# A change to a kernel

A Trainium2 kernel in Tile. Each change is traced through the code before it is run; then its result is given, and at the end why.

## The inputs

From the reference program:

~~~python
D_MODEL = 2048
BATCH = 1
SEQ = 256
DEPTH = 2
NORM_EPS = 1e-6
MIX_WIDTH = D_MODEL
CONV_CH = MIX_WIDTH // 2
CONV_K = 3
GLA_HEADS = 4
GLA_DV = (MIX_WIDTH // 2) // GLA_HEADS
GLA_DK = GLA_DV // 2
GLA_GATE_RANK = 16
GLA_GATE_TEMP = 16.0
GLA_CHUNK = 64
ATTN_HEADS = 16
ATTN_HEAD_DIM = D_MODEL // ATTN_HEADS
DILATED_GROUPS = ((128, 1), (512, 4), (2048, 16))
ATTN_BLOCK = 128
D_FF = 4 * D_MODEL
N_EVEN = (DEPTH + 1) // 2
N_ODD = DEPTH // 2
IN_SIZES = (CONV_CH, CONV_CH, CONV_CH, GLA_HEADS * GLA_DK, GLA_HEADS * GLA_DK,
            GLA_HEADS * GLA_DV, GLA_HEADS * GLA_DV, GLA_GATE_RANK)
IN_OFFSETS = tuple(int(v) for v in np.cumsum(IN_SIZES)[:-1])
IN_COLS = sum(IN_SIZES)
kernel_name = "hybrid_conv_gla_dilated_trunk"
_first_inputs = setup_inputs
_narrow_inputs = setup_inputs
~~~

The reference program's inputs, by name, type and shape:

~~~text
x: float32 [1, 256, 2048]
norm_mix_g: float32 [2, 2048]
norm_mlp_g: float32 [2, 2048]
final_norm_g: float32 [2048]
hyb_w_in: float32 [1, 2048, 6160]
conv_w: float32 [1, 3, 1024]
gla_w_gate2: float32 [1, 16, 512]
gla_b_gate: float32 [1, 512]
gla_norm_g: float32 [1, 256]
hyb_w_out: float32 [1, 2048, 2048]
attn_w_qkv: float32 [1, 2048, 6144]
attn_w_o: float32 [1, 2048, 2048]
mlp_w1: float32 [2, 2048, 8192]
mlp_w2: float32 [2, 8192, 2048]
~~~

## The kernel

This version passes the check below.

~~~python
import math
from collections import deque
from contextlib import ExitStack
import numpy as np
import concourse.bass as bass
import concourse.tile as tile
from concourse import mybir
from concourse._compat import with_exitstack
F32 = mybir.dt.float32
F32R = mybir.dt.float32r
U8 = mybir.dt.uint8
AF = mybir.ActivationFunctionType
OP = mybir.AluOpType
AX = mybir.AxisListType
P = 128
T = 256
D = 2048
NK = D // P
HEADS = 16
DH = 128
GH = 4
DK = 128
DV = 256
CONV = 1024
DFF = 8192
NCHUNK = 4
EPS = 1e-6
C_MIX0, C_MLP0, C_MIX1, C_MLP1, C_FIN = 0, 16, 32, 48, 64
C_CONV = 80
C_GLA = 104
N_VEC = 106
class Group:
    def __init__(self, src, first, n, kind, rhs, evac, korder=None):
        self.src, self.first, self.n, self.kind = src, first, n, kind
        self.rhs, self.evac, self.korder = rhs, evac, korder
        self.ps = {}
@with_exitstack
def trunk_kernel(ctx: ExitStack, tc, xin, vecs, w_in, w_gate, w_gate2, w_out, w_qkv, w_o, w1, w2, w2f,
                 cmat, dlmat, masks, out):
    nc = tc.nc
    pe, dve, act, pool = nc.tensor, nc.vector, nc.scalar, nc.gpsimd
    PSUM = bass.MemoryType.PSUM
    small = ctx.enter_context(tc.tile_pool(name="small", bufs=1))
    const = ctx.enter_context(tc.tile_pool(name="const", bufs=1))
    wts = ctx.enter_context(tc.tile_pool(name="wts", bufs=1))
    tmp = ctx.enter_context(tc.tile_pool(name="tmp", bufs=2))
    psum = ctx.enter_context(tc.tile_pool(name="psum", bufs=8, space=PSUM))
    ctx.enter_context(tc.manual_schedule())
    RAW, WB, LA, WARM = 4, 5, 4, 5
    def bank(name):
        return psum.tile([P, 512], F32, tag="ps", name=name)
    vec = small.tile([P, N_VEC], F32, name="vec")
    cm = small.tile([P, 2, P], F32, name="cm")
    ident, cums = cm[:, 0, :], cm[:, 1, :]
    ones = small.tile([P, 1], F32, name="ones")
    small.tile([P, 88], F32, name="fill")
    wts.tile([P, 16], F32, name="fill2")
    x = const.tile([P, NK, T], F32, name="x")
    gpool = tc.alloc_tile_pool(name="gla", bufs=1)
    msk = gpool.tile([P, 8, P], U8, name="msk")
    wg2 = gpool.tile([P, 512], F32, name="wg2")
    ap_ = {}
    def end_gla():
        while bg:
            advance()
        gpool.release()
        ap_["p"] = ctx.enter_context(tc.tile_pool(name="att", bufs=2, reuse_waits="tile"))
        ap_["dl"] = ap_["p"].tile([P, 2, 384], F32, bufs=1, name="dl")
        act.dma_start(ap_["dl"], dlmat)
    act.dma_start(vec, vecs)
    dve.memset(ones, 1.0)
    act.activation(tmp.tile([P, 8], F32, tag="rv", name="first")[:, :1], ones, AF.Copy)
    busy = tmp.tile([P, T], F32, tag="sqp", bufs=1, name="busy")
    pool.memset(busy, 0.0)
    p = bank("warm")
    for _ in range(WARM):
        pe.matmul(p[:, :T], lhsT=busy[:, :P], rhs=busy, start=True, stop=True)
    steps = []
    def add(g):
        for i in range(g.n):
            steps.append((g, i))
    raws, his, los = {}, {}, {}
    def parts(s):
        return (slice(0, 512), slice(512, 1024)) if s == 0 else (slice(0, 1024),)
    def load(s):
        g, i = steps[s]
        raws[s] = wts.tile([P, 1024], F32, tag="raw", bufs=RAW, name=f"raw{s}")
        for c in parts(s):
            nc.sync.dma_start(raws[s][:, c], g.src[g.first + i, :, c])
    def split_high(s):
        his[s] = wts.tile([P, 1024], F32R, tag="wh", bufs=WB, name=f"wh{s}")
        for c in parts(s):
            act.activation(his[s][:, c], raws[s][:, c], AF.Copy)
    def split_low(s):
        r = raws.pop(s)
        los[s] = wts.tile([P, 1024], F32R, tag="wl", bufs=WB, name=f"wl{s}")
        for c in parts(s):
            dve.tensor_tensor(los[s][:, c], r[:, c], his[s][:, c].bitcast(F32), op=OP.subtract)
    def mm(out_, lhsT, rhs, start, stop):
        pe.matmul(out_, lhsT=lhsT, rhs=rhs, start=start, stop=stop, skip_group_check=True)
    def three(p, wh, wl, rhs, start, stop):
        hi, lo = rhs[:, :T], rhs[:, T:]
        mm(p, wh, hi, start, False)
        mm(p, wh, lo, False, False)
        mm(p, wl, hi, False, stop)
    def part_of(g, j):
        return g.ps[j // 2][:, (j % 2) * T:(j % 2 + 1) * T]
    def sub_a(g, i, j, wh, wl):
        if j // 2 not in g.ps:
            g.ps[j // 2] = bank(f"acc{j // 2}")
        p = part_of(g, j)
        for kk in range(2):
            n = 2 * i + kk
            c = slice(kk * 512 + j * P, kk * 512 + (j + 1) * P)
            three(p, wh[:, c], wl[:, c], g.rhs(n), n == 0 and j % 2 == 0, n == 15)
    def sub_b(g, i, j, wh, wl):
        tt, kk = divmod(j, 2)
        if tt not in g.ps:
            g.ps[tt] = bank(f"accv{tt}")
        p = g.ps[tt]
        n = 2 * i + kk
        a = g.rhs(n)
        hi, lo = a[:, tt * P:(tt + 1) * P], a[:, T + tt * P:T + (tt + 1) * P]
        c = slice(kk * 512, (kk + 1) * 512)
        mm(p, hi, wh[:, c], n == 0, False)
        mm(p, lo, wh[:, c], False, False)
        mm(p, hi, wl[:, c], False, n == 15)
    def sub_g(g, i, j, wh, wl):
        if 0 not in g.ps:
            g.ps[0] = bank("accg")
        p = g.ps[0]
        for kk in range(2 * j, 2 * j + 2):
            n = 8 * i + kk
            c = slice(kk * P, (kk + 1) * P)
            three(p[:, :T], wh[:, c], wl[:, c], g.rhs(n), n == 0, n == 15)
    bg = []
    clock = [0]
    def advance():
        clock[0] += 1
        for item in bg:
            if item[1] <= clock[0]:
                wait = next(item[0], None)
                if wait is None:
                    bg.remove(item)
                else:
                    item[1] = clock[0] + wait
                return
    def spawn(gen, after=1):
        bg.append([gen, clock[0] + after])
    xs = {}
    def scale_split(k, col):
        t = const.tile([P, 2 * T], F32R, tag=f"xs{k}", name=f"xs{k}")
        g_ = vec[:, col + k:col + k + 1]
        act.activation(t[:, :T], x[:, k, :], AF.Copy, scale=g_)
        dve.scalar_tensor_tensor(t[:, T:], x[:, k, :], g_, t[:, :T].bitcast(F32),
                                 op0=OP.mult, op1=OP.subtract)
        xs[k] = t
    ssq = {}
    def square_sum(k, first=0):
        if k == first:
            ssq["a"] = const.tile([P, T], F32, tag="ssq", bufs=2, name="ssq")
            act.activation(ssq["a"], x[:, k, :], AF.Square)
            ssq["all"] = [ssq["a"]]
        else:
            sq = tmp.tile([P, T], F32, tag="sq", name="sq")
            act.activation(sq, x[:, k, :], AF.Square)
            dve.tensor_tensor(ssq["a"], ssq["a"], sq, op=OP.add)
    def square_sum_pool(k):
        if k == 0:
            ssq["p"] = const.tile([P, T], F32, tag="ssq", bufs=2, name="ssqp")
            pool.tensor_tensor(ssq["p"], x[:, k, :], x[:, k, :], op=OP.mult)
        else:
            sq = tmp.tile([P, T], F32, tag="sqp", bufs=1, name="sqp")
            pool.tensor_tensor(sq, x[:, k, :], x[:, k, :], op=OP.mult)
            pool.tensor_tensor(ssq["p"], ssq["p"], sq, op=OP.add)
    R = {}
    def rsqrt_cols(dst, src, scale, n):
        v = tmp.tile([P, 8], F32, tag="rv", name="rv")[:, :n]
        a = tmp.tile([P, 8], F32, tag="ra", name="ra")[:, :n]
        dve.tensor_scalar(v, src, scale, EPS, op0=OP.mult, op1=OP.add)
        act.activation(a, v, AF.Sqrt)
        dve.reciprocal(dst, a)
        dve.tensor_tensor(a, dst, dst, op=OP.mult)
        dve.tensor_tensor(a, a, v, op=OP.mult)
        dve.tensor_scalar(a, a, -0.5, 1.5, op0=OP.mult, op1=OP.add)
        dve.tensor_tensor(dst, dst, a, op=OP.mult)
    def norm_factor(last=False):
        p = bank("pss")
        for tt in range(2):
            for a in ssq["all"]:
                mm(p[:, tt:tt + 1], a[:, tt * P:(tt + 1) * P], ones, a is ssq["all"][0],
                   a is ssq["all"][-1])
        yield 1
        c = R["c"] = small.tile([P, 2], F32, tag="rc", bufs=2, name="rc")
        rsqrt_cols(c, p[:, :2], 1.0 / D, 2)
        yield 7
        p = bank("prb")
        for tt in range(2):
            pe.matmul(p[:, tt * P:(tt + 1) * P], lhsT=c[:, tt:tt + 1].to_broadcast([P, P]),
                      rhs=ident, start=True, stop=True)
        R["ps"] = p
        if last:
            return
        yield 1
        b = R["b"] = const.tile([P, T], F32, tag="rb", bufs=2, name="rb")
        act.activation(b, p[:, :T], AF.Copy)
        b2 = R["b2"] = const.tile([P, T], F32, tag="rb2", bufs=2, name="rb2")
        dve.tensor_tensor(b2, b, b, op=OP.mult)
        yield 1
    def grab(p, tag="u", bufs=4):
        u = tmp.tile([P, T], F32, tag=tag, bufs=bufs, name=tag)
        act.activation(u, p, AF.Copy)
        return u
    def split_into(t, v):
        act.activation(t[:, :T], v, AF.Copy)
        dve.tensor_tensor(t[:, T:], v, t[:, :T].bitcast(F32), op=OP.subtract)
    later = deque()
    def flush():
        while later:
            later.popleft()()
    def residual(k, p, col=None, last=False, mlp=False):
        if mlp:
            t = tmp.tile([P, T], F32, tag="t", bufs=3, name="t")
            dve.tensor_tensor(t, p, R["b2"], op=OP.mult)
            p = t
        dve.tensor_tensor(x[:, k, :], x[:, k, :], p, op=OP.add)
        if col is not None:
            def rest():
                if last:
                    if k == 0:
                        fp = ctx.enter_context(
                            tc.tile_pool(name="fin", bufs=1, reuse_waits="tile"))
                        xf["x"] = fp.tile([P, NK, T], F32, name="xf")
                    if k == NK - 1:
                        sq = tmp.tile([P, T], F32, tag="sq", name="sq")
                        act.activation(sq, x[:, k, :], AF.Square)
                        ssq["all"].append(sq)
                    else:
                        square_sum(k)
                    act.activation(xf["x"][:, k, :], x[:, k, :], AF.Copy,
                                   scale=vec[:, col + k:col + k + 1])
                else:
                    scale_split(k, col)
                    square_sum(k)
                if k == NK - 1 and not last:
                    spawn(norm_factor(), 15)
            later.append(rest)
    ys = {}
    def y_tile(k):
        ys[k] = const.tile([P, 2 * T], F32R, tag=f"ys{k}", name=f"ys{k}")
        return ys[k]
    gl = {"ended": 0}
    def evac_qk(pair):
        def f(j, p):
            if j == 0:
                gl["q", pair] = gpool.tile([P, 2, T], F32, tag="gq", bufs=2, name="gq")
                gl["k", pair] = gpool.tile([P, 2, T], F32, tag="gk", bufs=2, name="gk")
            u = grab(p) if pair == 0 else p
            def rest():
                if j < 2:
                    dve.scalar_tensor_tensor(gl["q", pair][:, j, :], u, DK ** -0.5, R["b"],
                                             op0=OP.mult, op1=OP.mult)
                else:
                    dve.tensor_tensor(gl["k", pair][:, j - 2, :], u, R["b"], op=OP.mult)
            if pair == 0:
                spawn(after_norm(rest))
            else:
                rest()
        return f
    def after_norm(f):
        while "b" not in R:
            yield 1
        f()
        yield 1
    def evac_v(store, i):
        def f(tt, p):
            if tt == 0:
                store[i] = (ap_["p"] if ap_ else gpool).tile([P, 2, 512], F32, tag="v", bufs=2, name="v")
            act.activation(store[i][:, tt, :], p, AF.Copy, scale=R["c"][:, tt:tt + 1])
        return f
    def evac_glow(j, p):
        t = grab(p, "sq", 2)
        ga = gl["ga"] = gpool.tile([32, T], F32, tag="ga", bufs=1, name="ga")
        dve.memset(ga, 1.0)
        def rest():
            dve.tensor_tensor(ga[:16, :], t[:16, :], R["b"][:16, :], op=OP.mult)
            spawn(gates(), 12)
        spawn(after_norm(rest), 2)
    def gates():
        la = gl["la"] = gpool.tile([P, 2, 512], F32, tag="la", bufs=1, name="la")
        ps = [bank("pz") for _ in range(2)]
        for tt in range(2):
            pe.matmul(ps[tt], lhsT=gl["ga"][:17, tt * P:(tt + 1) * P], rhs=wg2[:17, :],
                      start=True, stop=True)
        yield 3
        for tt in range(2):
            act.activation(la[:, tt, :], ps[tt], AF.Abs)
        act.activation(la, la, AF.Exp, scale=-1.0)
        act.activation(la, la, AF.Ln, bias=1.0)
        yield 1
        for tt in range(2):
            dve.scalar_tensor_tensor(la[:, tt, :], ps[tt], 0.0, la[:, tt, :], op0=OP.min,
                                     op1=OP.subtract)
        yield 1
    def gla_pair(pair):
        while gl["ended"] < pair:
            yield 1
        q, k = gl["q", pair], gl["k", pair]
        la = gl["la"]
        p = bank("pg")
        for h in range(2):
            for tt in range(2):
                c = (2 * pair + h) * P
                pe.matmul(p[:, h * T + tt * P:h * T + (tt + 1) * P], lhsT=la[:, tt, c:c + P],
                          rhs=cums, start=True, stop=True)
        yield 2
        G = gpool.tile([P, 2, T], F32, tag="G", name="G")
        act.activation(G.rearrange("p h t -> p (h t)"), p, AF.Copy)
        yield 2
        gs = gpool.tile([P, 2, 1], F32, tag="gs", name="gs")
        dve.tensor_tensor(gs, G[:, :, 63:64], G[:, :, 127:128], op=OP.add)
        AT = gpool.tile([P, 4, P], F32, tag="AT", name="AT")
        dve.memset(AT, 0.0)
        off = gpool.tile([P, 2, P], F32, tag="off", name="off")
        E, W, PS = {}, {}, {}
        def halves(t, b):
            v = t.rearrange("p h (n s b) -> p (h n) s b", s=2, b=b)
            return v[:, :, 0, :], v[:, :, 1, :]
        def expo(lv):
            b = 1 << lv
            e = E[lv] = gpool.tile([P, 2, T], F32, tag="E", bufs=2, name="E")
            if b <= 64:
                g0, g1 = halves(G, b)
                e0, e1 = halves(e, b)
                mid = g0[:, :, b - 1:b].to_broadcast([P, T // b, b])
                dve.tensor_tensor(e0, mid, g0, op=OP.subtract)
                if b < 64:
                    dve.tensor_tensor(e1, g1, mid, op=OP.subtract)
                else:
                    dve.tensor_copy(e1, g1)
        def exp(lv):
            e = E[lv]
            if lv < 7:
                act.activation(e, e, AF.Exp)
                return
            act.activation(e[:, :, 128:192], G[:, :, 128:192], AF.Exp)
            for h in range(2):
                g_, e_ = G[:, h, :], e[:, h, :]
                act.activation(e_[:, :64], g_[:, :64], AF.Exp, scale=-1.0, bias=gs[:, h, :])
                act.activation(e_[:, 64:128], g_[:, 64:128], AF.Exp, scale=-1.0,
                               bias=g_[:, 127:128])
                act.activation(e_[:, 192:], g_[:, 192:], AF.Exp, bias=g_[:, 191:192])
        def weigh(lv):
            b = 1 << lv
            w = W[lv] = gpool.tile([P, 2, T], F32, tag="W", bufs=2, name="W")
            e = E.pop(lv)
            for s, src in ((0, k), (1, q)):
                dve.tensor_tensor(halves(w, b)[s], halves(e, b)[s], halves(src, b)[s], op=OP.mult)
        def score(lv):
            p = PS[lv] = bank("psc")
            for h in range(2):
                if lv == 7:
                    w = W[lv]
                    pe.matmul(p[:, h * P:(h + 1) * P], lhsT=w[:, h, :P], rhs=w[:, h, P:],
                              start=True, stop=True)
                else:
                    for tt in range(2):
                        c = slice(tt * P, (tt + 1) * P)
                        l, r = (k, q) if lv < 0 else (W[lv], W[lv])
                        pe.matmul(p[:, (2 * h + tt) * P:(2 * h + tt + 1) * P], lhsT=l[:, h, c],
                                  rhs=r[:, h, c], start=True, stop=True)
        def merge(lv):
            p = PS.pop(lv)
            W.pop(lv, None)
            if lv == 7:
                act.activation(off.rearrange("p h t -> p (h t)"), p[:, :T], AF.Copy)
            else:
                m = msk[:, lv + 1, :].unsqueeze(1).to_broadcast([P, 4, P])
                dve.copy_predicated(AT, m, p.rearrange("p (b t) -> p b t", b=4))
        for st in range(9):
            if st < 8:
                expo(st)
                yield 2
                exp(st)
            yield 2 if st < 8 else 6
            score(st - 1)
            yield 1
            if st < 8:
                weigh(st)
            yield 2
            merge(st - 1)
            yield 1
        if pair == 0:
            r = gl["r"].rearrange("p n t -> p (n t)")
            act.activation(r, r, AF.Silu)
        yield 3
        v = gl["v"][pair]
        for h in range(2):
            po = bank("po")
            for dvt in range(2):
                c = slice(h * DV + dvt * P, h * DV + (dvt + 1) * P)
                o_ = po[:, dvt * T:(dvt + 1) * T]
                mm(o_[:, :P], v[:, 0, c], AT[:, 2 * h, :], True, True)
                mm(o_[:, P:], v[:, 0, c], off[:, h, :], True, False)
                mm(o_[:, P:], v[:, 1, c], AT[:, 2 * h + 1, :], False, True)
                yield 1
            sq = gpool.tile([P, 2, T], F32, tag="E", bufs=2, name="osq")
            act.activation(sq.rearrange("p d t -> p (d t)"), po, AF.Square)
            yield 4
            pss = bank("pos")
            for tt in range(2):
                for dvt in range(2):
                    mm(pss[:, tt:tt + 1], sq[:, dvt, tt * P:(tt + 1) * P], ones, dvt == 0,
                       dvt == 1)
            yield 1
            rc = tmp.tile([P, 2], F32, tag="orc", name="orc")
            rsqrt_cols(rc, pss[:, :2], 1.0 / DV, 2)
            yield 8
            prb = bank("porb")
            for tt in range(2):
                pe.matmul(prb[:, tt * P:(tt + 1) * P], lhsT=rc[:, tt:tt + 1].to_broadcast([P, P]),
                          rhs=ident, start=True, stop=True)
            yield 2
            rb = gpool.tile([P, T], F32, tag="orb", bufs=1, name="orb")
            act.activation(rb, prb[:, :T], AF.Copy)
            y = gpool.tile([P, 2, T], F32, tag="W", bufs=2, name="oy")
            for dvt in range(2):
                n = (2 * pair + h) * 2 + dvt
                dve.scalar_tensor_tensor(y[:, dvt, :], po[:, dvt * T:(dvt + 1) * T],
                                         vec[:, C_GLA + dvt:C_GLA + dvt + 1], rb,
                                         op0=OP.mult, op1=OP.mult)
                dve.tensor_tensor(y[:, dvt, :], y[:, dvt, :], gl["r"][:, n, :], op=OP.mult)
                split_into(y_tile(8 + n), y[:, dvt, :])
                yield 1
        gl["ended"] += 1
    def evac_r(half):
        def f(j, p):
            u = grab(p)
            n = 4 * half + j
            def rest():
                if n == 0:
                    gl["r"] = gpool.tile([P, 8, T], F32, name="r")
                pool.tensor_tensor(gl["r"][:, n, :], u, R["b"], op=OP.mult)
            later.append(rest)
        return f
    cv = {}
    def evac_conv(which, half):
        def f(j, p):
            n = 4 * half + j
            if which == "c":
                u = cv[n] = gpool.tile([P, T], F32, tag=f"cc{j}", bufs=1, name=f"cc{j}")
                act.activation(u, p, AF.Copy)
                return
            u = grab(p)
            def rest_x():
                pool.tensor_tensor(u, u, cv[n], op=OP.mult)
                pool.tensor_tensor(u, u, R["b2"], op=OP.mult)
                y = cv[n]
                w = [vec[:, C_CONV + i * 8 + n:C_CONV + i * 8 + n + 1] for i in range(3)]
                yield 3 + 2 * j
                act.activation(y, u, AF.Copy, scale=w[2])
                yield 3
                for s in (1, 2):
                    dve.scalar_tensor_tensor(y[:, s:], u[:, :T - s], w[2 - s], y[:, s:],
                                             op0=OP.mult, op1=OP.add)
            def rest_b():
                pool.tensor_tensor(u, u, R["b"], op=OP.mult)
                pool.tensor_tensor(u, u, cv[n], op=OP.mult)
                yield 4 + 2 * j
                split_into(y_tile(n), u)
            spawn(rest_x() if which == "x" else rest_b())
        return f
    at = {}
    def evac_aqk(pair):
        def f(j, p):
            if j == 0:
                at["q", pair] = ap_["p"].tile([P, 2, T], F32, tag="gq", name="aq")
                at["k", pair] = ap_["p"].tile([P, 2, T], F32, tag="gk", name="ak")
            dst = at["q" if j < 2 else "k", pair][:, j % 2, :]
            dve.tensor_tensor(dst, p, R["b"], op=OP.mult)
            if j == 3:
                (spawn(head(2 * pair), 4), spawn(head(2 * pair + 1), 5))
        return f
    def head(h):
        q, k = at["q", h // 2][:, h % 2, :], at["k", h // 2][:, h % 2, :]
        v = at["v"][h // 4]
        vc = slice((h % 4) * DH, (h % 4 + 1) * DH)
        slope = 2.0 ** (-8.0 * (h + 1) / HEADS)
        bias = ap_["p"].tile([P, 384], F32, tag="bias", name="bias")
        dve.scalar_tensor_tensor(bias, ap_["dl"][:, 0, :], slope, ap_["dl"][:, 1, :], op0=OP.mult, op1=OP.add)
        ps = bank("pqk")
        pe.matmul(ps[:, :P], lhsT=q[:, :P], rhs=k[:, :P], start=True, stop=True)
        pe.matmul(ps[:, P:384], lhsT=q[:, P:], rhs=k, start=True, stop=True)
        yield 1
        st = ap_["p"].tile([P, 3, P], F32, tag="st", name="st")
        sf = st.rearrange("p b t -> p (b t)")
        dve.scalar_tensor_tensor(sf, ps[:, :384], DH ** -0.5, bias, op0=OP.mult, op1=OP.add)
        nm = ap_["p"].tile([P, 3], F32, tag="nm", name="nm")
        dve.tensor_reduce(nm, st, axis=AX.X, op=OP.max, negate=True)
        dve.tensor_tensor(nm[:, 1:2], nm[:, 1:2], nm[:, 2:3], op=OP.min)
        z = ap_["p"].tile([P, 2], F32, tag="z", name="z")
        act.activation(sf[:, :P], sf[:, :P], AF.Exp, bias=nm[:, 0:1], accum_out=z[:, 0:1])
        act.activation(sf[:, P:], sf[:, P:], AF.Exp, bias=nm[:, 1:2], accum_out=z[:, 1:2])
        yield 2
        dve.reciprocal(z, z)
        dve.tensor_scalar(sf[:, :P], sf[:, :P], z[:, 0:1], None, op0=OP.mult)
        dve.tensor_scalar(sf[:, P:], sf[:, P:], z[:, 1:2], None, op0=OP.mult)
        yield 9
        pt = bank("ppt")
        for b in range(3):
            pe.transpose(pt[:, b * P:(b + 1) * P], st[:, b, :], ident)
        yield 1
        pT = ap_["p"].tile([P, 384], F32, tag="pT", name="pT")
        act.activation(pT, pt[:, :384], AF.Copy)
        yield 3
        po = bank("pao")
        mm(po[:, :T], v[:, 0, vc], pT[:, :T], True, False)
        mm(po[:, P:T], v[:, 1, vc], pT[:, T:], False, True)
        yield 1
        y = y_tile(h)
        split_into(y, po[:, :T])
        yield 1
    hs = {}
    def evac_h(i):
        def f(j, p):
            u = tmp.tile([P, T], F32, tag="u", bufs=4, name="u")
            act.activation(u, p, AF.Relu)
            n = 4 * i + j
            def rest():
                dve.tensor_tensor(u, u, u, op=OP.mult)
                hs[n] = const.tile([P, 2 * T], F32R, tag=f"ys{n}", name=f"hs{n}")
                split_into(hs[n], u)
            later.append(rest)
        return f
    xf = {}
    def add_mlp(layer, col, last=False):
        per = DFF // NCHUNK // 512
        for c in range(NCHUNK):
            for i in range(per):
                g = (layer * NCHUNK + c) * per + i
                add(Group(w1, g * 8, 8, "a", lambda n: xs[n], evac_h(i)))
            for i in range(4):
                g = (layer * NCHUNK + c) * 4 + i
                fin = c == NCHUNK - 1
                if last and fin and i == 3:
                    for j in range(4):
                        add(Group(w2f, 2 * j, 2, "g", lambda n: hs[n],
                                  lambda _, p, j=j: residual(12 + j, p, col, True, True)))
                    continue
                add(Group(w2, g * 8, 8, "a", lambda n: hs[n],
                          lambda j, p, i=i, fin=fin: residual(
                              4 * i + j, p, col if fin else None, last and fin, True)))
    YORDER = [0, 1, 2, 3, 8, 9, 10, 11, 12, 13, 14, 15, 4, 5, 6, 7]
    gl["v"], at["v"] = {}, {}
    X = lambda n: xs[n]
    triggers = {}
    for pair in range(2):
        add(Group(w_in, 32 * pair, 8, "a", X, evac_qk(pair)))
        if pair == 0:
            add(Group(w_gate, 0, 2, "g", X, evac_glow))
        add(Group(w_in, 32 * pair + 8, 8, "b", X, evac_v(gl["v"], pair)))
        triggers[len(steps)] = lambda pair=pair: spawn(gla_pair(pair), 6)
        if pair == 0:
            add(Group(w_in, 16, 8, "a", X, evac_r(0)))
            add(Group(w_in, 24, 8, "a", X, evac_r(1)))
    for half in range(2):
        for i, which in enumerate("cxb"):
            add(Group(w_in, 48 + 8 * (3 * half + i), 8, "a", X, evac_conv(which, half)))
    for i in range(4):
        add(Group(w_out, 8 * i, 8, "a", lambda n: ys[YORDER[n]],
                  lambda j, p, i=i: residual(4 * i + j, p, C_MLP0)))
    triggers[len(steps) + 8 * (DFF // 512 // NCHUNK)] = end_gla
    add_mlp(0, C_MIX1)
    for quad in range(4):
        add(Group(w_qkv, 24 * quad, 8, "b", X, evac_v(at["v"], quad)))
        for s in range(2):
            add(Group(w_qkv, 24 * quad + 8 + 8 * s, 8, "a", X, evac_aqk(2 * quad + s)))
    for i in range(4):
        add(Group(w_o, 8 * i, 8, "a", lambda n: ys[n],
                  lambda j, p, i=i: residual(4 * i + j, p, C_MLP1)))
    add_mlp(1, C_FIN, last=True)
    def load_x(i):
        nc.sync.dma_start(x[:, 2 * i:2 * i + 2, :], xin[:, 2 * i:2 * i + 2, :])
    def first_scale(i):
        for k in (2 * i, 2 * i + 1):
            scale_split(k, C_MIX0)
            if k < 12:
                square_sum_pool(k)
    for i in range(RAW):
        load_x(i)
        load(i)
    for s in range(LA):
        first_scale(s)
        split_high(s)
        split_low(s)
        load_x(s + 4)
        load(s + RAW)
    act.dma_start(cm, cmat)
    act.dma_start(wg2[:17, :], w_gate2)
    def first_norm():
        for k in range(12, NK):
            square_sum(k, 12)
            yield 2
        ssq["all"] = [ssq["a"], ssq["p"]]
        yield 8
        yield from norm_factor()
    spawn(first_norm(), 16)
    def load_masks():
        for i in range(2):
            m = gpool.tile([P, 2, T], F32, tag="E", bufs=2, name="mload")
            mf = m.rearrange("p h t -> p (h t)")
            nc.sync.dma_start(mf, masks[:, 512 * i:512 * (i + 1)])
            pool.tensor_copy(msk[:, 4 * i:4 * i + 4, :].rearrange("p m t -> p (m t)"), mf)
            yield 8
    spawn(load_masks(), 40)
    SUB = {"a": (sub_a, 4), "b": (sub_b, 4), "g": (sub_g, 4)}
    for s, (g, i) in enumerate(steps):
        if s in triggers:
            flush()
            triggers[s]()
        if s < 4:
            first_scale(s + 4)
        if s + LA < len(steps):
            split_high(s + LA)
        f, n = SUB[g.kind]
        wh, wl = his.pop(s), los.pop(s)
        for j in range(n):
            f(g, i, j, wh, wl)
            if j == 1:
                if s + LA < len(steps):
                    split_low(s + LA)
                if s + LA + RAW < len(steps):
                    load(s + LA + RAW)
            flush()
            if i == g.n - 1:
                if g.kind == "a" and j % 2 == 1:
                    g.evac(j - 1, part_of(g, j - 1))
                    g.evac(j, part_of(g, j))
                    del g.ps[j // 2]
                elif g.kind == "b" and j % 2 == 1:
                    g.evac(j // 2, g.ps.pop(j // 2))
                elif g.kind == "g" and j == n - 1:
                    g.evac(0, g.ps.pop(0)[:, :T])
            advance()
    flush()
    while bg:
        advance()
    for _ in norm_factor(last=True):
        pass
    xf = xf["x"]
    cuts = [0, 1, 2, 4, 6, 8, 10, 12, 14, 16]
    for a, b in zip(cuts, cuts[1:]):
        dve.tensor_tensor(xf[:, a:b, :], xf[:, a:b, :],
                          R["ps"][:, :T].unsqueeze(1).to_broadcast([P, b - a, T]), op=OP.mult)
        nc.sync.dma_start(out[:, a:b, :], xf[:, a:b, :])
def _blocks(w):
    n = w.shape[1] // 512
    return np.ascontiguousarray(
        w.reshape(8, 2, P, n, 512).transpose(3, 0, 2, 1, 4)).reshape(n * 8, P, 1024)
def _constants():
    i = np.arange(P)
    cm = np.zeros((P, 2, P), np.float32)
    cm[:, 0] = np.eye(P)
    cm[:, 1] = ((i[:, None] <= i[None, :]) & (i[:, None] // 64 == i[None, :] // 64)) / 16.0
    dl = np.zeros((P, 2, 3, P), np.float32)
    for b, (q0, k0) in enumerate(((0, 0), (P, 0), (P, P))):
        d = (q0 + i)[:, None] - (k0 + i)[None, :]
        n = (d >= 0) * ((d <= 128) * 1 + (d % 4 == 0) * 1 + (d % 16 == 0) * 1)
        dl[:, 0, b] = np.where(n > 0, -d, 0)
        dl[:, 1, b] = np.where(n > 0, np.log(np.maximum(n, 1)), -1e30)
    m = np.zeros((P, 8, P), np.float32)
    m[:, 0] = np.eye(P)
    for lv in range(7):
        b = 1 << lv
        same = i[:, None] // (2 * b) == i[None, :] // (2 * b)
        m[:, lv + 1] = same & ((i[:, None] // b) % 2 == 0) & ((i[None, :] // b) % 2 == 1)
    return cm, dl.reshape(P, 2, 384), m.reshape(P, 1024)
def _layout(x, norm_mix_g, norm_mlp_g, final_norm_g, hyb_w_in, conv_w, gla_w_gate2, gla_b_gate,
            gla_norm_g, hyb_w_out, attn_w_qkv, attn_w_o, mlp_w1, mlp_w2):
    f = lambda a: np.asarray(a)
    col = lambda v: f(v).reshape(-1, P).T
    a = {}
    a["xin"] = np.ascontiguousarray(f(x)[0].T.reshape(NK, P, T).transpose(1, 0, 2))
    a["vecs"] = np.ascontiguousarray(np.concatenate(
        [col(norm_mix_g[0]), col(norm_mlp_g[0]), col(norm_mix_g[1]), col(norm_mlp_g[1]),
         col(final_norm_g), col(conv_w[0][0]), col(conv_w[0][1]), col(conv_w[0][2]),
         col(gla_norm_g[0])], axis=1))
    w = f(hyb_w_in[0])
    ab, ac, ax, q, k, v, r, g = np.split(w, np.cumsum([1024] * 3 + [512] * 2 + [1024] * 2), axis=1)
    parts = []
    for pr in range(2):
        c = slice(pr * 256, pr * 256 + 256)
        parts += [q[:, c], k[:, c], v[:, pr * 512:pr * 512 + 512]] + [r] * (pr == 0)
    for h in range(2):
        c = slice(h * 512, h * 512 + 512)
        parts += [ac[:, c], ax[:, c], ab[:, c]]
    a["w_in"] = _blocks(np.concatenate(parts, axis=1))
    gp = np.zeros((2, P, 8, P), np.float32)
    gp[..., :16] = g.reshape(2, 8, P, 16).transpose(0, 2, 1, 3)
    a["w_gate"] = gp.reshape(2, P, 1024)
    a["w_gate2"] = np.concatenate([f(gla_w_gate2[0]), f(gla_b_gate[0])[None]], axis=0)
    wo = f(hyb_w_out[0]).reshape(NK, P, D)
    a["w_out"] = _blocks(wo[[0, 1, 2, 3, 8, 9, 10, 11, 12, 13, 14, 15, 4, 5, 6, 7]].reshape(D, D))
    w = f(attn_w_qkv[0])
    parts = []
    for quad in range(4):
        parts.append(w[:, 4096 + quad * 512:4096 + quad * 512 + 512])
        for s in range(2):
            c = quad * 512 + s * 256
            parts += [w[:, c:c + 256], w[:, 2048 + c:2048 + c + 256]]
    a["w_qkv"] = _blocks(np.concatenate(parts, axis=1))
    a["w_o"] = _blocks(f(attn_w_o[0]))
    a["w1"] = np.concatenate([_blocks(f(mlp_w1[l])) for l in range(2)])
    a["w2"] = np.concatenate([_blocks(f(mlp_w2[l]).reshape(NCHUNK, D, D)[c])
                              for l in range(2) for c in range(NCHUNK)])[:-8]
    a["w2f"] = np.ascontiguousarray(
        f(mlp_w2[1])[-D:, -512:].reshape(2, 8, P, 4, P).transpose(3, 0, 2, 1, 4)).reshape(8, P, 1024)
    a["cmat"], a["dlmat"], a["masks"] = _constants()
    return a
_ORDER = ["xin", "vecs", "w_in", "w_gate", "w_gate2", "w_out", "w_qkv", "w_o", "w1", "w2", "w2f",
          "cmat", "dlmat", "masks"]
def kernel(**inputs):
    import concourse.bacc as bacc
    from concourse.bass_utils import run_bass_kernel_spmd
    nc = bacc.Bacc("TRN2", target_bir_lowering=False, num_devices=1)
    arrays = {n: np.ascontiguousarray(v) for n, v in _layout(**inputs).items()}
    aps = {n: nc.dram_tensor(n, arrays[n].shape, mybir.dt.from_np(arrays[n].dtype),
                             kind="ExternalInput").ap() for n in _ORDER}
    out = nc.dram_tensor("out_dram", (P, NK, T), F32, kind="ExternalOutput").ap()
    with tile.TileContext(nc) as tc:
        trunk_kernel(tc, **aps, out=out)
    r = run_bass_kernel_spmd(nc, [arrays], core_ids=[0])
    o = r.results[0]["out_dram"]
    return np.ascontiguousarray(o.transpose(2, 1, 0)).reshape(1, T, D)
~~~

## The check

Each version is built for the chip and then run in the instruction-level simulator with its race detector on. The run must end, and the outputs must be finite and agree with the reference within bounds. A version can fail by a data race, a semaphore race, a deadlock, NaN or inf, wrong values, a read of memory that it has not written, or a refusal by the build. The simulator fills memory that was never written with NaN and refuses most reads of bytes that still belong to an earlier tile. Tile gives a tile its slot at its first write; tiles of one tag take their slots in the order in which the code first writes them, while other ready work may be reordered; a deadlock over slots is found when the kernel is built.

## Change 1, to the kernel above

~~~diff
--- before.py
+++ after.py
@@ -58,8 +58,8 @@
     x = const.tile([P, NK, T], F32, name="x")
     gpool = tc.alloc_tile_pool(name="gla", bufs=1)
     msk = gpool.tile([P, 8, P], U8, name="msk")
-    wg2 = gpool.tile([P, 512], F32, name="wg2")
-    ap_ = {}
+    wg2 = gpool.tile([64, 512], F32, name="wg2")
+    ap_, gl = {}, {"ended": 0}
     def end_gla():
         while bg:
             advance()
@@ -72,6 +72,10 @@
     act.activation(tmp.tile([P, 8], F32, tag="rv", name="first")[:, :1], ones, AF.Copy)
     busy = tmp.tile([P, T], F32, tag="sqp", bufs=1, name="busy")
     pool.memset(busy, 0.0)
+    pool.memset(wg2[:32, :], 0.0)
+    wg3 = [const.tile([P, 4, P], F32R, tag=f"ys{4 + i}", name=f"wg3{i}") for i in range(4)]
+    for t in wg3:
+        pool.memset(t.bitcast(F32), 0.0)
     p = bank("warm")
     for _ in range(WARM):
         pe.matmul(p[:, :T], lhsT=busy[:, :P], rhs=busy, start=True, stop=True)
@@ -84,15 +88,32 @@
         return (slice(0, 512), slice(512, 1024)) if s == 0 else (slice(0, 1024),)
     def load(s):
         g, i = steps[s]
+        if g.kind == "h":
+            raws[s] = wts.tile([P, 1024], F32, tag="raw", bufs=RAW, name=f"raw{s}")
+            nc.sync.dma_start(raws[s][:, :256], g.src)
+            return
         raws[s] = wts.tile([P, 1024], F32, tag="raw", bufs=RAW, name=f"raw{s}")
         for c in parts(s):
             nc.sync.dma_start(raws[s][:, c], g.src[g.first + i, :, c])
     def split_high(s):
+        if steps[s][0].kind == "h":
+            r = raws[s][:, :256].rearrange("p (k c) -> p k c", c=16)
+            for q in range(4):
+                act.activation(wg3[q][:, :, :16], r[:, 4 * q:4 * q + 4, :], AF.Copy)
+            his[s] = None
+            return
         his[s] = wts.tile([P, 1024], F32R, tag="wh", bufs=WB, name=f"wh{s}")
         for c in parts(s):
             act.activation(his[s][:, c], raws[s][:, c], AF.Copy)
     def split_low(s):
         r = raws.pop(s)
+        if steps[s][0].kind == "h":
+            r = r[:, :256].rearrange("p (k c) -> p k c", c=16)
+            for q in range(4):
+                dve.tensor_tensor(wg3[q][:, :, 32:48], r[:, 4 * q:4 * q + 4, :],
+                                  wg3[q][:, :, :16].bitcast(F32), op=OP.subtract)
+            los[s] = None
+            return
         los[s] = wts.tile([P, 1024], F32R, tag="wl", bufs=WB, name=f"wl{s}")
         for c in parts(s):
             dve.tensor_tensor(los[s][:, c], r[:, c], his[s][:, c].bitcast(F32), op=OP.subtract)
@@ -105,10 +126,32 @@
         mm(p, wl, hi, False, stop)
     def part_of(g, j):
         return g.ps[j // 2][:, (j % 2) * T:(j % 2 + 1) * T]
+    s_now = [0]
+    def early(g, i, j, wh, wl):
+        if j < 3:
+            todo = [(1, jj) for jj in ((0, 1), (2, 3), ())[j]] + [(0, jj) for jj in ((), (), (0, 1))[j]]
+        else:
+            todo = [(0, 2), (0, 3)]
+        for high, jj in todo:
+            p = part_of(g, jj)
+            for kk in range(2):
+                n = 2 * i + kk
+                c = slice(kk * 512 + jj * P, kk * 512 + (jj + 1) * P)
+                hi, lo = g.rhs(n)[:, :T], g.rhs(n)[:, T:]
+                if high:
+                    mm(p, wh[:, c], hi, n == 0 and jj % 2 == 0, False)
+                    mm(p, wh[:, c], lo, False, False)
+                else:
+                    mm(p, wl[:, c], hi, False, n == 15)
     def sub_a(g, i, j, wh, wl):
+        if i == 0 and j == 0:
+            g.ps = {jj: bank(f"acc{jj}") for jj in range(2)}
         if j // 2 not in g.ps:
             g.ps[j // 2] = bank(f"acc{j // 2}")
         p = part_of(g, j)
+        if s_now[0] < 7:
+            early(g, i, j, wh, wl)
+            return
         for kk in range(2):
             n = 2 * i + kk
             c = slice(kk * 512 + j * P, kk * 512 + (j + 1) * P)
@@ -133,6 +176,11 @@
             n = 8 * i + kk
             c = slice(kk * P, (kk + 1) * P)
             three(p[:, :T], wh[:, c], wl[:, c], g.rhs(n), n == 0, n == 15)
+    def sub_h(g, i, j, wh, wl):
+        if 0 not in g.ps:
+            g.ps[0] = bank("accg")
+        for n in range(4 * j, 4 * j + 4):
+            mm(g.ps[0], wg3[n // 4][:, n % 4, :], g.rhs(n), n == 0, n == 15)
     bg = []
     clock = [0]
     def advance():
@@ -249,7 +297,6 @@
     def y_tile(k):
         ys[k] = const.tile([P, 2 * T], F32R, tag=f"ys{k}", name=f"ys{k}")
         return ys[k]
-    gl = {"ended": 0}
     def evac_qk(pair):
         def f(j, p):
             if j == 0:
@@ -279,18 +326,21 @@
             act.activation(store[i][:, tt, :], p, AF.Copy, scale=R["c"][:, tt:tt + 1])
         return f
     def evac_glow(j, p):
-        t = grab(p, "sq", 2)
-        ga = gl["ga"] = gpool.tile([32, T], F32, tag="ga", bufs=1, name="ga")
+        t = tmp.tile([P, T], F32, tag="sq", name="gt")
+        act.activation(t[:64, :], p[:64, :T], AF.Copy)
+        dve.tensor_tensor(t[:16, :], t[:16, :], p[:16, T:], op=OP.add)
+        ga = gl["ga"] = gpool.tile([64, T], F32, tag="ga", bufs=1, name="ga")
         dve.memset(ga, 1.0)
         def rest():
             dve.tensor_tensor(ga[:16, :], t[:16, :], R["b"][:16, :], op=OP.mult)
+            dve.tensor_tensor(ga[32:48, :], t[32:48, :], R["b"][32:48, :], op=OP.mult)
             spawn(gates(), 12)
         spawn(after_norm(rest), 2)
     def gates():
         la = gl["la"] = gpool.tile([P, 2, 512], F32, tag="la", bufs=1, name="la")
         ps = [bank("pz") for _ in range(2)]
         for tt in range(2):
-            pe.matmul(ps[tt], lhsT=gl["ga"][:17, tt * P:(tt + 1) * P], rhs=wg2[:17, :],
+            pe.matmul(ps[tt], lhsT=gl["ga"][:49, tt * P:(tt + 1) * P], rhs=wg2[:49, :],
                       start=True, stop=True)
         yield 3
         for tt in range(2):
@@ -479,47 +529,59 @@
             dst = at["q" if j < 2 else "k", pair][:, j % 2, :]
             dve.tensor_tensor(dst, p, R["b"], op=OP.mult)
             if j == 3:
-                (spawn(head(2 * pair), 4), spawn(head(2 * pair + 1), 5))
+                spawn(heads(pair), 4)
         return f
-    def head(h):
-        q, k = at["q", h // 2][:, h % 2, :], at["k", h // 2][:, h % 2, :]
-        v = at["v"][h // 4]
-        vc = slice((h % 4) * DH, (h % 4 + 1) * DH)
-        slope = 2.0 ** (-8.0 * (h + 1) / HEADS)
-        bias = ap_["p"].tile([P, 384], F32, tag="bias", name="bias")
-        dve.scalar_tensor_tensor(bias, ap_["dl"][:, 0, :], slope, ap_["dl"][:, 1, :], op0=OP.mult, op1=OP.add)
-        ps = bank("pqk")
-        pe.matmul(ps[:, :P], lhsT=q[:, :P], rhs=k[:, :P], start=True, stop=True)
-        pe.matmul(ps[:, P:384], lhsT=q[:, P:], rhs=k, start=True, stop=True)
+    def heads(pair):
+        hp = (2 * pair, 2 * pair + 1)
+        v = at["v"][pair // 2]
+        ps, st, z, pt, pT = {}, {}, {}, {}, {}
+        for h in hp:
+            q, k = at["q", pair][:, h % 2, :], at["k", pair][:, h % 2, :]
+            ps[h] = bank("pqk")
+            pe.matmul(ps[h][:, :P], lhsT=q[:, :P], rhs=k[:, :P], start=True, stop=True)
+            pe.matmul(ps[h][:, P:384], lhsT=q[:, P:], rhs=k, start=True, stop=True)
+        for h in hp:
+            slope = 2.0 ** (-8.0 * (h + 1) / HEADS)
+            bias = ap_["p"].tile([P, 384], F32, tag="bias", name="bias")
+            dve.scalar_tensor_tensor(bias, ap_["dl"][:, 0, :], slope, ap_["dl"][:, 1, :],
+                                     op0=OP.mult, op1=OP.add)
+            yield 1
+            s_ = st[h] = ap_["p"].tile([P, 3, P], F32, tag="st", name="st")
+            sf = s_.rearrange("p b t -> p (b t)")
+            dve.scalar_tensor_tensor(sf, ps[h][:, :384], DH ** -0.5, bias, op0=OP.mult, op1=OP.add)
+            nm = ap_["p"].tile([P, 3], F32, tag="nm", name="nm")
+            dve.tensor_reduce(nm, s_, axis=AX.X, op=OP.max, negate=True)
+            dve.tensor_tensor(nm[:, 1:2], nm[:, 1:2], nm[:, 2:3], op=OP.min)
+            zz = z[h] = ap_["p"].tile([P, 2], F32, tag="z", name="z")
+            act.activation(sf[:, :P], sf[:, :P], AF.Exp, bias=nm[:, 0:1], accum_out=zz[:, 0:1])
+            act.activation(sf[:, P:], sf[:, P:], AF.Exp, bias=nm[:, 1:2], accum_out=zz[:, 1:2])
+            yield 2
+        for h in hp:
+            sf = st[h].rearrange("p b t -> p (b t)")
+            dve.reciprocal(z[h], z[h])
+            dve.tensor_scalar(sf[:, :P], sf[:, :P], z[h][:, 0:1], None, op0=OP.mult)
+            dve.tensor_scalar(sf[:, P:], sf[:, P:], z[h][:, 1:2], None, op0=OP.mult)
+            yield 1
+        yield 7
+        for h in hp:
+            pt[h] = bank("ppt")
+            for b in range(3):
+                pe.transpose(pt[h][:, b * P:(b + 1) * P], st[h][:, b, :], ident)
         yield 1
-        st = ap_["p"].tile([P, 3, P], F32, tag="st", name="st")
-        sf = st.rearrange("p b t -> p (b t)")
-        dve.scalar_tensor_tensor(sf, ps[:, :384], DH ** -0.5, bias, op0=OP.mult, op1=OP.add)
-        nm = ap_["p"].tile([P, 3], F32, tag="nm", name="nm")
-        dve.tensor_reduce(nm, st, axis=AX.X, op=OP.max, negate=True)
-        dve.tensor_tensor(nm[:, 1:2], nm[:, 1:2], nm[:, 2:3], op=OP.min)
-        z = ap_["p"].tile([P, 2], F32, tag="z", name="z")
-        act.activation(sf[:, :P], sf[:, :P], AF.Exp, bias=nm[:, 0:1], accum_out=z[:, 0:1])
-        act.activation(sf[:, P:], sf[:, P:], AF.Exp, bias=nm[:, 1:2], accum_out=z[:, 1:2])
-        yield 2
-        dve.reciprocal(z, z)
-        dve.tensor_scalar(sf[:, :P], sf[:, :P], z[:, 0:1], None, op0=OP.mult)
-        dve.tensor_scalar(sf[:, P:], sf[:, P:], z[:, 1:2], None, op0=OP.mult)
-        yield 9
-        pt = bank("ppt")
-        for b in range(3):
-            pe.transpose(pt[:, b * P:(b + 1) * P], st[:, b, :], ident)
+        for h in hp:
+            pT[h] = ap_["p"].tile([P, 384], F32, tag="pT", name="pT")
+            act.activation(pT[h], pt[h][:, :384], AF.Copy)
+        yield 4
+        po = bank("pao")
+        for h in hp:
+            vc = slice((h % 4) * DH, (h % 4 + 1) * DH)
+            o_ = po[:, (h % 2) * T:(h % 2 + 1) * T]
+            mm(o_, v[:, 0, vc], pT[h][:, :T], h % 2 == 0, False)
+            mm(o_[:, P:], v[:, 1, vc], pT[h][:, T:], False, True)
         yield 1
-        pT = ap_["p"].tile([P, 384], F32, tag="pT", name="pT")
-        act.activation(pT, pt[:, :384], AF.Copy)
-        yield 3
-        po = bank("pao")
-        mm(po[:, :T], v[:, 0, vc], pT[:, :T], True, False)
-        mm(po[:, P:T], v[:, 1, vc], pT[:, T:], False, True)
-        yield 1
-        y = y_tile(h)
-        split_into(y, po[:, :T])
-        yield 1
+        for h in hp:
+            split_into(y_tile(h), po[:, (h % 2) * T:(h % 2 + 1) * T])
+            yield 1
     hs = {}
     def evac_h(i):
         def f(j, p):
@@ -557,7 +619,7 @@
     for pair in range(2):
         add(Group(w_in, 32 * pair, 8, "a", X, evac_qk(pair)))
         if pair == 0:
-            add(Group(w_gate, 0, 2, "g", X, evac_glow))
+            add(Group(w_gate, 0, 1, "h", X, evac_glow))
         add(Group(w_in, 32 * pair + 8, 8, "b", X, evac_v(gl["v"], pair)))
         triggers[len(steps)] = lambda pair=pair: spawn(gla_pair(pair), 6)
         if pair == 0:
@@ -596,7 +658,8 @@
         load_x(s + 4)
         load(s + RAW)
     act.dma_start(cm, cmat)
-    act.dma_start(wg2[:17, :], w_gate2)
+    act.dma_start(wg2[:16, :], w_gate2[:16, :])
+    act.dma_start(wg2[32:49, :], w_gate2)
     def first_norm():
         for k in range(12, NK):
             square_sum(k, 12)
@@ -613,8 +676,9 @@
             pool.tensor_copy(msk[:, 4 * i:4 * i + 4, :].rearrange("p m t -> p (m t)"), mf)
             yield 8
     spawn(load_masks(), 40)
-    SUB = {"a": (sub_a, 4), "b": (sub_b, 4), "g": (sub_g, 4)}
+    SUB = {"a": (sub_a, 4), "b": (sub_b, 4), "g": (sub_g, 4), "h": (sub_h, 4)}
     for s, (g, i) in enumerate(steps):
+        s_now[0] = s
         if s in triggers:
             flush()
             triggers[s]()
@@ -641,6 +705,8 @@
                     g.evac(j // 2, g.ps.pop(j // 2))
                 elif g.kind == "g" and j == n - 1:
                     g.evac(0, g.ps.pop(0)[:, :T])
+                elif g.kind == "h" and j == n - 1:
+                    g.evac(0, g.ps.pop(0))
             advance()
     flush()
     while bg:
@@ -695,9 +761,7 @@
         c = slice(h * 512, h * 512 + 512)
         parts += [ac[:, c], ax[:, c], ab[:, c]]
     a["w_in"] = _blocks(np.concatenate(parts, axis=1))
-    gp = np.zeros((2, P, 8, P), np.float32)
-    gp[..., :16] = g.reshape(2, 8, P, 16).transpose(0, 2, 1, 3)
-    a["w_gate"] = gp.reshape(2, P, 1024)
+    a["w_gate"] = np.ascontiguousarray(g.reshape(NK, P, 16).transpose(1, 0, 2)).reshape(P, 256)
     a["w_gate2"] = np.concatenate([f(gla_w_gate2[0]), f(gla_b_gate[0])[None]], axis=0)
     wo = f(hyb_w_out[0]).reshape(NK, P, D)
     a["w_out"] = _blocks(wo[[0, 1, 2, 3, 8, 9, 10, 11, 12, 13, 14, 15, 4, 5, 6, 7]].reshape(D, D))
~~~

### Trace

1. The diff, in order:
- `wg2` goes to `[64, 512]`, still 2048 bytes per partition; `gl` moves up.
- Pool memsets `wg2[:32]` and four new `wg3` tiles `[P, 4, P]` F32R on tags `ys4` to `ys7`.
- `load`, `split_high` and `split_low` get kind "h" branches.
- `early` reorders matmuls for steps 0 to 6; `sub_a` names two banks at once.
- `sub_h` accumulates 16 matmuls of width 512 in one bank.
- `evac_glow` and `gates` use rows 0 to 15 and 32 to 48.
- `head` becomes `heads(pair)`: both heads share a `pao` bank, with new yields.
- `w_gate` becomes one (P, 256) block, and `wg2` is filled by two DMAs.

2. Who writes `wg3`? Each tile has 4 × 128 × 4 = 2048 bytes, equal to `[P, 2 * T]` F32R of the `ys` tags, so no tag grows. The memset covers all 512 columns. `split_high` then writes columns 0:16 and `split_low` columns 32:48 of each block. `sub_h` reads all 128 columns of `wg3[n // 4][:, n % 4, :]`, so unused ones are zero, never NaN. The four q trips cover k = 0..15, and `g.reshape(NK, P, 16).transpose(1, 0, 2)` puts row k*128+p at [p, k], matching `c=16`.

3. Is the reuse of `ys4` to `ys7` safe? The group is step 8. The next holders are `y_tile(4)` to `y_tile(7)`, from `rest_b` of conv half 1, dozens of steps later. Every `wg3` reader precedes that in the code, so the slot wait is satisfiable.

4. Is `pool.memset(t.bitcast(F32), 0.0)` legal? It is an SBUF target with a 4-byte dtype. Zero is the same bits in both types. Every other producer of an F32R matmul operand writes through an F32R view, and this one does not. A builder rule about rounded operands would be the place where this stops; the Trainium skill does not say that one exists. This remains a residual risk.

5. Step 8 bookkeeping. `load(8)` runs at s=0, j=1 and fills `raws[8][:, :256]`; only those columns are read. `split_high(8)` runs at s=4 and `split_low(8)` at s=4, j=1. `his` and `los` hold None and are popped harmlessly. `i == g.n - 1` is 0 == 0, so evacuation occurs at j=3, after n=15.

6. Does `early` keep the sum? At s=0: j=0 does high for jj 0 and 1, j=1 high for 2 and 3, j=2 low for 0 and 1, j=3 low for 2 and 3. All four parts get hi·hi, hi·lo, lo·hi. Start is set only for n=0 with jj 0 or 2. The Trainium skill's PSUM page says such a start clears written bits for the whole bank, and that a later write without start overwrites where they are clear. jj=1 and jj=3 come after their bank's start and use other columns, so they overwrite first and then add. s=3 gives n=6, 7 with no start. s=7 takes the old path with n=14, 15 and sets stop. Both banks exist because `g.ps` is filled at i=0, j=0.

7. Do early bank names disturb later groups? `acc1` is first written at j=2, as before, and a slot is given at first write. After j=1 of the last trip `del g.ps[0]` runs, and `g.ps[1]` remains for j=2 and 3.

8. Gate arithmetic. Rows 0:16 of the bank hold whi·xhi in :T and whi·xlo in T:. Rows 32:48 hold wlo·xhi in :T. The copy takes `p[:64, :T]`; the add has one PSUM input and one SBUF input. `ga` rows 0:16 and 32:48 are scaled by `R["b"]`, with equal start partitions, and row 48 stays 1. `wg2` rows 0:16 are weights, 16:32 zero, 32:48 weights, 48 bias. The K=49 product adds both halves and the bias once. The `[:16]` DMA follows the memset of `[:32]` through a tracked overlap; rows 32:49 have one writer, and all 49 read rows are written.

9. Timing of the gate, now four clocks earlier. `first_norm` runs at 16, 18, 20, 22, 24, 32, 33, 40, 41, so `R["b"]` exists at 41, and it ends at 42. Masks take 43, the four qk rests 44 to about 52 with masks again near 51, and the glow rest about 53. `gates` begins about 65, and its last `la` write is emitted about 69. The trigger is at s=17, clock 68, so `gla_pair(0)` starts at 74. `la` is complete with five clocks to spare. The `sq` tile `gt` is held from 35 to 53 with no further `sq` allocation in between.

10. `heads` slots. Tags `bias`, `st`, `nm`, `z`, `pT` have two slots, and a pair takes two of each. With start at +4 the points are 5, 7, 8, 10, 11, 12, 19 (transposes), 20 (pT), 24 (pao), 25 and 26 (splits). The next pair starts 32 clocks later at the earliest, so pairs do not interleave. Bank use peaks at two `pqk` or two `ppt` plus two accumulators, under 8.

11. Are `ys[14]` and `ys[15]` new before `w_o` reads them? If not, the dict would return layer 0's tiles. With c the last qkv evacuation clock, splits are emitted at c+25 and c+26. Step 7 of `w_o`, the first to use n=14, begins after clock c+29. The order holds by three clocks, and no other generator competes: the preceding pair ended about c-6 and no norm is spawned there.

12. The shared `pao` bank. The even head writes columns 0:256 with start, then adds to 128:256. The odd head writes 256:512 without start; its bits are clear, so it overwrites, then adds to 384:512. Both sets of matmuls precede both splits. `at["v"][pair // 2]` equals the old `h // 4`, and `z` is filled by both Exp calls before its reciprocal.

13. Weighing. No step gives wrong bytes, an unmet slot wait or an unwritten read. The riskiest new access is `sub_h` reading whole `wg3` blocks, closed by `pool.memset(t.bitcast(F32), 0.0)`. The closest order is `ys[15]` against `w_o`, closed by the count in step 11. What remains is a possible refusal over the F32 view in step 4. The forecast is a pass.

Verdict before the run: it passes the check (chance of passing: 80 in 100).

### Result

The version passed the check. It also gave the right result on a Trainium2 chip.

## Why change 1 passed

A near version was refused by the build:

~~~text
ValueError: Not enough space for pool "gla" with 58.03125 kb per partition, max_allocated=0 in MemoryType.SB. There was 53.71875 kb per partition left
  Pool allocated at kernel.py:59
  line 792, in kernel: trunk_kernel(tc, **aps, out=out)
~~~

From that version to this one:

~~~diff
--- before.py
+++ after.py
@@ -74,6 +74,7 @@
     pool.memset(busy, 0.0)
     pool.memset(wg2[:32, :], 0.0)
-    gl["wg3"] = gpool.tile([P, NK, P], F32R, name="wg3")
-    pool.memset(gl["wg3"].bitcast(F32), 0.0)
+    wg3 = [const.tile([P, 4, P], F32R, tag=f"ys{4 + i}", name=f"wg3{i}") for i in range(4)]
+    for t in wg3:
+        pool.memset(t.bitcast(F32), 0.0)
     p = bank("warm")
     for _ in range(WARM):
@@ -97,6 +98,7 @@
     def split_high(s):
         if steps[s][0].kind == "h":
-            wg3 = gl["wg3"]
-            act.activation(wg3[:, :, :16], raws[s][:, :256].rearrange("p (k c) -> p k c", c=16), AF.Copy)
+            r = raws[s][:, :256].rearrange("p (k c) -> p k c", c=16)
+            for q in range(4):
+                act.activation(wg3[q][:, :, :16], r[:, 4 * q:4 * q + 4, :], AF.Copy)
             his[s] = None
             return
@@ -107,7 +109,8 @@
         r = raws.pop(s)
         if steps[s][0].kind == "h":
-            wg3 = gl["wg3"]
-            dve.tensor_tensor(wg3[:, :, 32:48], r[:, :256].rearrange("p (k c) -> p k c", c=16),
-                              wg3[:, :, :16].bitcast(F32), op=OP.subtract)
+            r = r[:, :256].rearrange("p (k c) -> p k c", c=16)
+            for q in range(4):
+                dve.tensor_tensor(wg3[q][:, :, 32:48], r[:, 4 * q:4 * q + 4, :],
+                                  wg3[q][:, :, :16].bitcast(F32), op=OP.subtract)
             los[s] = None
             return
@@ -178,5 +181,5 @@
             g.ps[0] = bank("accg")
         for n in range(4 * j, 4 * j + 4):
-            mm(g.ps[0], gl["wg3"][:, n, :], g.rhs(n), n == 0, n == 15)
+            mm(g.ps[0], wg3[n // 4][:, n % 4, :], g.rhs(n), n == 0, n == 15)
     bg = []
     clock = [0]
~~~

The place that could most easily have broken is the storage for the compact gate weights. `sub_h` needs `NK` blocks of `P` columns in 4-byte elements: 16 × 128 × 4 = 8192 bytes, or 8 KB per partition.

The near version allocated this as `gl["wg3"] = gpool.tile([P, NK, P], F32R, name="wg3")`, and the build message says that pool "gla" then needs 58.03125 kb where 53.71875 kb is left. Without that tile the pool needs 58.03125 − 8 = 50.03125 kb, which fits with 3.6875 kb to spare.

The line that keeps it right is `wg3 = [const.tile([P, 4, P], F32R, tag=f"ys{4 + i}", name=f"wg3{i}") for i in range(4)]`. Each tile is 4 × 128 × 4 = 2048 bytes, exactly the `[P, 2 * T]` F32R tile that `y_tile` puts under the same tag, so `const` does not grow either.

The borrowing is sound in time. The gate group is step 8. The next holders of `ys4` to `ys7` come from `rest_b` of conv half 1, whose conv groups start at step 73. The deciding rule, a pool must fit the bytes left in its partition, comes from the message; the sharing of slots by tag comes from the code.

The trace in hindsight. The forecast was right. Step 2 decided it, by counting 2048 bytes per `wg3` tile against the `ys` tags. Step 3 supplied the other half, that every reader of `wg3` comes before `y_tile(4)`. The trace did not total the "gla" pool; its growth argument sufficed, since `wg2` and `ga` keep their bytes per partition.

The recount agrees on the clocks of step 9 (`la` last written at 69, `gla_pair(0)` at 74) and of step 11 (splits at c+25 and c+26, `w_o` step 7 starting at c+29).

The doubt left open in step 4, a refusal over `pool.memset(t.bitcast(F32), 0.0)`, is settled: the build accepted it, and the chip gave the right result.

To carry over. When a change adds a large short-lived tile, compute its bytes per partition and see whether its pool or a borrowed tag has to grow. For a borrowed tag, also check that the tile's last reader comes before the tag's next writer in code order.
